# Transformer trunk: mLSTM and RG-LRU mixer, attention, and gated feed-forward layers

A Trainium2 kernel in Tile, and a series of changes to it. Each change is traced through the code, then its result is given.

The kernel streams weights in `raw` tiles, splits each into a high part `hi` (ACT) and a remainder `lo` (DVE), and multiplies both with split activations on PE into `acc` banks. `emit_step` runs one half-tile of weights per step, emits splits three steps ahead, and then calls `run_tasks` once, which advances generator tasks by one round each. Those tasks evacuate `acc`, build the norms, gates, scans and heads, and signal each other through `flags`; `take` and `give` admit one holder of the `mx` banks at a time. Tagged pools (`s8`, `m4`, `ev`, `acc`, `tp`, `mx`) hand a slot on when all accesses to its earlier tile are done, so a wait is harmless as long as what it waits for does not itself stand behind that wait.

## The inputs

The reference program's inputs, by name, type and shape:

~~~text
x: float32 [1, 256, 2048]
e_norm: float32 [1, 2048]
e_w_in: float32 [1, 2048, 5136]
e_gate_b: float32 [1, 16]
e_conv_w: float32 [1, 4, 1024]
e_conv_b: float32 [1, 1024]
e_rg_wa: float32 [1, 2, 8, 128, 128]
e_rg_ba: float32 [1, 2, 1024]
e_rg_wx: float32 [1, 2, 8, 128, 128]
e_rg_bx: float32 [1, 2, 1024]
e_rg_lam: float32 [1, 2, 1024]
e_head_g: float32 [1, 1024]
e_w_out: float32 [1, 2048, 2048]
o_norm: float32 [1, 2048]
o_w_qkv: float32 [1, 2048, 6144]
o_w_o: float32 [1, 2048, 2048]
f_norm: float32 [2, 2048]
f_w1: float32 [2, 2048, 5632]
f_w3: float32 [2, 2048, 5632]
f_w2: float32 [2, 5632, 2048]
final_norm: float32 [2048]
~~~

## The kernel

This version passes the check below.

~~~python
from contextlib import ExitStack
import numpy as np
import concourse.bass as bass
import concourse.tile as tile
from concourse import mybir
from concourse._compat import with_exitstack
F32 = mybir.dt.float32
F32R = mybir.dt.float32r
AF = mybir.ActivationFunctionType
ALU = mybir.AluOpType
PSUM = bass.MemoryType.PSUM
D = 2048
S = 256
P = 128
KB = D // P
CW = 512
NCD = D // CW
MH = 4
DK = 128
DV = 256
RB = 8
AH = 16
DH = 128
UPS = ((0, 6), (6, 11))
EPS = 1e-6
BIG = 1e30
G_E, G_F0, G_O, G_F1 = 0, 16, 32, 48
C_W, C_B = 64, 96
C_BA, C_BX, C_LAM, C_HG = 104, 120, 136, 152
C_N = 160
RAW_BUFS = 4
SPLIT_BUFS = 4
AHEAD = 3
SLOTS = 8
SLOT = 2064
EV_BUFS = 6
M4_BUFS = 6
CONC = 3
LAG = 1
WARM = 9
RS0 = 9
ORDER = "v0 x0 x1 q0 v1 q1 o0 o1 g0 g1"
class Chunk:
    def __init__(self, evac):
        self.acc = None
        self.at_once = getattr(evac, "at_once", False)
        self.evac = evac
@with_exitstack
def trunk_kernel(ctx: ExitStack, tc: tile.TileContext, a, out):
    nc = tc.nc
    V, A, PE, GP, SP = nc.vector, nc.scalar, nc.tensor, nc.gpsimd, nc.sync
    const = ctx.enter_context(tc.tile_pool(name="const", bufs=1))
    rawp = ctx.enter_context(tc.tile_pool(name="rawp", bufs=RAW_BUFS))
    whp = ctx.enter_context(tc.tile_pool(name="whp", bufs=SPLIT_BUFS))
    wlp = ctx.enter_context(tc.tile_pool(name="wlp", bufs=SPLIT_BUFS))
    evp = ctx.enter_context(tc.tile_pool(name="evp", bufs=EV_BUFS))
    s8p = ctx.enter_context(tc.tile_pool(name="s8p", bufs=SLOTS))
    m4p = ctx.enter_context(tc.tile_pool(name="m4p", bufs=M4_BUFS))
    rbp = ctx.enter_context(tc.tile_pool(name="rbp", bufs=2))
    smp = ctx.enter_context(tc.tile_pool(name="smp", bufs=6))
    accp = ctx.enter_context(tc.tile_pool(name="accp", bufs=4, space=PSUM))
    tpp = ctx.enter_context(tc.tile_pool(name="tpp", bufs=2, space=PSUM))
    mxp = ctx.enter_context(tc.tile_pool(name="mxp", bufs=2, space=PSUM))
    ctx.enter_context(tc.manual_schedule())
    def slot(shape, dt=F32, name="s8"):
        t = s8p.tile([P, SLOT], dt, tag="s8", name=name)
        n = int(np.prod(shape))
        v = t[:, :n]
        if len(shape) == 1:
            return v
        pat = {2: "p (a b) -> p a b", 3: "p (a b c) -> p a b c", 4: "p (a b c d) -> p a b c d"}[len(shape)]
        return v.rearrange(pat, **dict(zip("abcd"[1:], shape[1:])))
    def m4(shape, name="m4", dt=F32):
        t = m4p.tile([P, 1040], dt, tag="m4", name=name)
        n = int(np.prod(shape))
        return t[:, :n].rearrange("p (a b) -> p a b", b=shape[1])
    def ev(name="ev"):
        return evp.tile([P, CW], F32, tag="ev", name=name)
    def tp(name="tp"):
        return tpp.tile([P, 2, 256], F32, tag="tp", name=name)
    def mx(name="mx"):
        return mxp.tile([P, CW], F32, tag="mx", name=name)
    held = {"mx": False}
    def lag():
        for _ in range(LAG):
            yield
    def take():
        while held["mx"]:
            yield
        held["mx"] = True
    def give():
        held["mx"] = False
    def sm(n, name="sm"):
        t = smp.tile([P, 32], F32, tag="sm", name=name)
        return t[:, :n]
    def bcast(ap_dram, n):
        return bass.AP(tensor=ap_dram.tensor, offset=ap_dram.offset, ap=[[0, P], [1, n]])
    cpk = const.tile([P, C_N], F32, name="cpk")
    cst = const.tile([P, 3, P], F32, name="cst")
    ehr = const.tile([MH, MH, P], F32R, name="ehr")
    gbias = const.tile([P, 16], F32, name="gbias")
    ident, upper, lower = cst[:, 0, :], cst[:, 1, :], cst[:, 2, :]
    ones = const.tile([P, P], F32, name="ones")
    half = const.tile([P, 16], F32, name="half")
    hgh = const.tile([P, RB], F32, name="hgh")
    xT = const.tile([P, KB, 2, S], F32R, name="xT")
    def transpose(o, i, n=P):
        PE.transpose(o, i, ident[:n, :n])
    def power(dst, src, n):
        GP.tensor_tensor(dst, src, half[:, :n], op=ALU.pow)
    items = []
    steps = []
    x_in = {}
    def load_xT(k0, n):
        i, r = divmod(k0, 8)
        if i not in x_in:
            x_in[i] = slot((8, S), name="xin")
        SP.dma_start(x_in[i][:, r:r + n, :], a["xT"][:, k0:k0 + n, :])
    def use_xT(kb):
        src = x_in[kb // 8][:, kb % 8, :]
        g = cpk[:, G_E + kb:G_E + kb + 1]
        A.mul(xT[:, kb, 0, :], src, g)
        V.scalar_tensor_tensor(
            xT[:, kb, 1, :], src, g, xT[:, kb, 0, :].bitcast(F32), op0=ALU.mult, op1=ALU.subtract
        )
    def wload(src, n):
        def load(t):
            if n < 4:
                m = 2 if n else 1
                for k in range(0, 4, m):
                    load_xT(4 * n + k, m)
                    SP.dma_start(t[:, k:k + m, :], src[:, k:k + m, :])
                return
            SP.dma_start(t, src)
        return load
    loaded = {}
    pos = {"load": 0, "split": 0}
    def emit_load():
        i = pos["load"]
        if i < len(items):
            t = rawp.tile([P, 4, CW], F32, tag="raw", name="raw")
            items[i](t)
            loaded[i] = t
            pos["load"] += 1
    splits = {}
    def emit_split(s):
        st = steps[s]
        it = st["item"]
        raw = loaded[it][:, 2 * st["half"]:2 * st["half"] + 2, :]
        hi = whp.tile([P, 2, CW], F32R, tag="wh", name="wh")
        lo = wlp.tile([P, 2, CW], F32R, tag="wl", name="wl")
        for k in (0, 1) if s < 2 else (slice(0, 2),):
            if s < 2:
                use_xT(2 * s + k)
            elif s < KB // 2:
                use_xT(2 * s)
                use_xT(2 * s + 1)
            A.copy(hi[:, k], raw[:, k])
            V.tensor_tensor(lo[:, k], raw[:, k], hi[:, k].bitcast(F32), op=ALU.subtract)
        splits[s] = (hi, lo)
        if st["last_half"]:
            loaded.pop(it)
            emit_load()
    def add_unit(src, ch, kb0, first, last, act):
        items.append(wload(src, len(items)))
        it = len(items) - 1
        for h in range(2):
            steps.append({
                "item": it, "half": h, "last_half": h == 1, "ch": ch, "kb": kb0 + 2 * h, "act": act,
                "first": first and h == 0, "last": last and h == 1, "wide": False, "before": None,
            })
    def add_chunk(src, n_kg, act, evac, kgs=None):
        ch = Chunk(evac)
        for j, kg in enumerate(kgs or range(n_kg)):
            add_unit(src[kg], ch, 4 * kg, j == 0, j == n_kg - 1, act)
        return ch
    def add_blocks(units):
        for i in range(0, len(units), 2):
            pair = []
            for src, act, evac in units[i:i + 2]:
                items.append(wload(src, len(items)))
                pair.append((len(items) - 1, Chunk(evac), act))
            for h in range(2):
                for it, ch, act in pair:
                    steps.append({
                        "item": it, "half": h, "last_half": h == 1, "ch": ch, "kb": 8 * h, "act": act,
                        "first": h == 0, "last": h == 1, "wide": True, "before": None,
                    })
    urgent, queue, active = [], [], []
    def advance(lst):
        for g in list(lst):
            try:
                next(g)
            except StopIteration:
                lst.remove(g)
    def run_tasks():
        advance(urgent)
        while queue and len(active) < CONC:
            active.append(queue.pop(0))
        advance(active)
    flags = set()
    def until(flag):
        n = 0
        while flag not in flags:
            run_tasks()
            n += 1
            assert n < 10000, flag
    def narrow(st, hi, lo, toks):
        for j in range(2):
            x2 = st["act"](st["kb"] + j)
            f, e = st["first"] and j == 0, st["last"] and j == 1
            for t in toks:
                xh, xl = (x2[:, i, t * P:(t + 1) * P] for i in range(2))
                acc = st["ch"].acc[t]
                PE.matmul(acc, xh, hi[:, j, :], start=f, stop=False)
                PE.matmul(acc, xh, lo[:, j, :], start=False, stop=False)
                PE.matmul(acc, xl, hi[:, j, :], start=False, stop=e)
    def emit_step(s):
        st = steps[s]
        if st["before"]:
            st["before"]()
        for f in range(s, min(s + AHEAD + 1, len(steps))):
            if f not in splits and f >= pos["split"]:
                emit_split(f)
                pos["split"] = f + 1
        ch = st["ch"]
        hi, lo = splits.pop(s)
        if ch.acc is None:
            ch.acc = [accp.tile([P, CW], F32, tag="acc", name="acc") for _ in range(1 if st["wide"] else 2)]
        if st["wide"]:
            acc = ch.acc[0]
            wh, wl = (w.rearrange("p a (b f) -> p (a b) f", f=P) for w in (hi, lo))
            for j in range(8):
                x2 = st["act"](st["kb"] + j)
                f, e = st["first"] and j == 0, st["last"] and j == 7
                PE.matmul(acc, wh[:, j, :], x2.rearrange("p a b -> p (a b)"), start=f, stop=False)
                PE.matmul(acc[:, :S], wl[:, j, :], x2[:, 0, :], start=False, stop=e)
        else:
            narrow(st, hi, lo, (0, 1))
        run_tasks()
        if st["last"]:
            g = ch.evac(ch)
            if ch.at_once:
                next(g, None)
            urgent.append(g)
    def act_x(kb):
        return xT[:, kb]
    cur = {}
    def split2(dst, src):
        A.copy(dst[:, 0, :], src)
        V.tensor_tensor(dst[:, 1, :], src, dst[:, 0, :].bitcast(F32), op=ALU.subtract)
    def join(acc, dst):
        A.copy(dst, acc[:, S:])
        V.tensor_tensor(dst, acc[:, :S], dst, op=ALU.add)
    def rstd_rows(r):
        dg = ev("dg")
        for t in range(2):
            V.tensor_scalar(dg[:, t * P:(t + 1) * P], ident, r[:, t:t + 1], None, op0=ALU.mult)
        yield
        yield from lag()
        yield from take()
        ps = mx("rbp")
        for t in range(2):
            PE.matmul(ps[:, t * P:(t + 1) * P], ones, dg[:, t * P:(t + 1) * P], start=True, stop=True)
        yield
        rb = rbp.tile([P, S], F32, tag="rb", name="rb")
        V.tensor_copy(rb, ps[:, :S])
        give()
        cur["rB"] = rb
    def norm_evac(n, gains, ssq, xt, last=False):
        def gen(ch):
            c0 = (n % 2) * CW
            xs = [xt[n // 2][:, t, c0:c0 + CW] for t in range(2)]
            for t in range(2):
                V.tensor_tensor(xs[t], ch.acc[t], xs[t], op=ALU.add)
            for t in range(2):
                j = ev("sqj")
                A.activation(j, xs[t], AF.Square, accum_out=ssq[:, t, n:n + 1])
            ch.acc = None
            if last:
                yield
                for t in range(2):
                    V.tensor_tensor(xs[t], xs[t], cur["fg"][:, n * CW:(n + 1) * CW], op=ALU.mult)
                if n == NCD - 2:
                    cur["part"] = const.tile([P, 2], F32, name="ssq_part")
                    V.tensor_reduce(cur["part"], ssq[:, :, :NCD - 1], axis=mybir.AxisListType.X, op=ALU.add)
                    V.tensor_scalar(cur["part"], cur["part"], D * EPS, None, op0=ALU.add)
                return
            yield
            for p in range(2):
                if p and n < NCD - 1:
                    yield
                ps = tp("nT")
                for k in range(2):
                    f0 = (2 * p + k) * P
                    for t in range(2):
                        transpose(ps[:, k, t * P:(t + 1) * P], xs[t][:, f0:f0 + P])
                for k in range(2):
                    kb = 4 * n + 2 * p + k
                    g = cpk[:, gains + kb:gains + kb + 1]
                    A.mul(xT[:, kb, 0, :], ps[:, k, :], g)
                    V.scalar_tensor_tensor(
                        xT[:, kb, 1, :], ps[:, k, :], g, xT[:, kb, 0, :].bitcast(F32),
                        op0=ALU.mult, op1=ALU.subtract,
                    )
            flags.add(f"xT{gains}_{n}")
            if n == NCD - 1:
                r = const.tile([P, 2], F32, name=f"rstd{gains}")
                V.tensor_reduce(r, ssq, axis=mybir.AxisListType.X, op=ALU.add)
                V.tensor_scalar(r, r, 1.0 / D, EPS, op0=ALU.mult, op1=ALU.add)
                power(r, r, 2)
                yield
                yield from rstd_rows(r)
                cur["rstd"] = r
                flags.add(f"rstd{gains}")
        gen.at_once = n == NCD - 1
        return gen
    def act_norm(gains):
        def act(kb):
            until(f"xT{gains}_{kb // 4}")
            return act_x(kb)
        return act
    rg = {}
    def rg_block(b):
        def gen(ch):
            if b == 0:
                rg["xc"] = slot((RB, S), name="xc")
            xc = rg["xc"][:, b, :]
            e = ev("xr")
            xp = e[:, :260]
            V.memset(e[:, 0:2], 0.0)
            V.memset(e[:, 258:260], 0.0)
            while "rstd_e" not in flags:
                yield
            join(ch.acc[0], e[:, 2:258])
            ch.acc = None
            V.tensor_tensor(e[:, 2:258], e[:, 2:258], cur["rB"], op=ALU.mult)
            yield
            w = cpk[:, C_W + 4 * b:C_W + 4 * b + 4]
            A.activation(
                xc, xp[:, 2:258], AF.Identity, bias=cpk[:, C_B + b:C_B + b + 1], scale=w[:, 2:3],
            )
            for j in (0, 1, 3):
                V.scalar_tensor_tensor(xc, xp[:, j:j + S], w[:, j:j + 1], xc, op0=ALU.mult, op1=ALU.add)
            if b == RB - 1:
                queue.append(rg_scans())
            yield
        return gen
    def rg_scans():
        while "gates" not in flags:
            yield
        rg["h"] = slot((RB, S), name="rgh")
        wts = [rg_weights(0)]
        for c in range(RB // 2):
            if c + 1 < RB // 2:
                wts.append(rg_weights(c + 1))
            yield from rg_scan(c, wts.pop(0))
    def rg_weights(c):
        wt = m4((8, P), name="rgw")
        GP.dma_start(wt, a["rgw"][c])
        return wt.rearrange("p (k d b) f -> p k d b f", k=2, d=2)
    def rg_scan(c, wt):
        xc = rg["xc"][:, 2 * c:2 * c + 2, :]
        s1, s2 = slot((2, 2, 2, S), name="rg1"), slot((2, 2, 2, S), name="rg2")
        ta, tt = s1[:, 0], s1[:, 1]
        tx, te = s2[:, 0], s2[:, 1]
        for b in range(2):
            for d in range(2):
                q = 8 * d + 2 * c + b
                ps = tp("rgp").rearrange("p a b -> p (a b)")
                for k in range(2):
                    PE.matmul(ps[:, k * S:(k + 1) * S], wt[:, k, d, b, :], xc[:, b, :], start=True, stop=True)
                th = ev("tha")
                A.activation(th[:, :S], ps[:, :S], AF.Tanh, scale=0.5, bias=rg["hb"][:, q:q + 1])
                A.activation(tx[:, d, b, :], ps[:, S:], AF.Tanh, scale=0.5, bias=rg["hb"][:, 16 + q:17 + q])
                yield
                A.activation(ta[:, d, b, :], th[:, :S], AF.Exp, scale=rg["hc"][:, q:q + 1], bias=rg["hc"][:, q:q + 1])
                A.activation(tt[:, d, b, :], th[:, :S], AF.Tanh, scale=rg["nhc"][:, q:q + 1], bias=rg["nhc"][:, q:q + 1])
                V.scalar_tensor_tensor(tx[:, d, b, :], tx[:, d, b, :], 1.0, xc[:, b, :], op0=ALU.add, op1=ALU.mult)
        yield
        A.square(te, ta)
        V.scalar_tensor_tensor(tt, te, 1.0, tt, op0=ALU.add, op1=ALU.mult)
        yield
        A.activation(tt, tt, AF.Sqrt, scale=0.25)
        yield
        V.tensor_tensor(tx, tx, tt, op=ALU.mult)
        for b in range(2):
            V.tensor_tensor_scan(
                rg["h"][:, 2 * c + b, :], ta[:, 0, b, :], tx[:, 0, b, :], 0.0, op0=ALU.mult, op1=ALU.add
            )
        yield
        for b in range(2):
            V.tensor_tensor_scan(
                te[:, 1, b, ::-1], ta[:, 1, b, ::-1], tx[:, 1, b, ::-1], 0.0, op0=ALU.mult, op1=ALU.add
            )
        hs = rg["h"][:, 2 * c:2 * c + 2, :]
        V.tensor_tensor(hs, hs, te[:, 1], op=ALU.add)
        flags.add(f"rgh{c}")
        yield
    def gr_block(b):
        def gen(ch):
            if b % 4 == 0:
                rg["g"] = m4((4, S), "gr")
            t = rg["g"]
            g = t[:, b % 4, :]
            join(ch.acc[0], g)
            ch.acc = None
            V.tensor_tensor(g, g, cur["rB"], op=ALU.mult)
            yield
            if b % 4 < 3:
                return
            yield
            A.activation(t, t, AF.Gelu_apprx_tanh)
            yield
            b0 = b - 3
            while not {f"rgh{b0 // 2}", f"rgh{b0 // 2 + 1}"} <= flags:
                yield
            yt = ys["y", 8 + b0] = slot((4, 2, S), F32R, name="yb")
            V.tensor_tensor(t, t, rg["h"][:, b0:b0 + 4, :], op=ALU.mult)
            yield
            A.copy(yt[:, :, 0, :], t)
            yield
            V.tensor_tensor(yt[:, :, 1, :], t, yt[:, :, 0, :].bitcast(F32), op=ALU.subtract)
            for k in range(4):
                flags.add(f"y{8 + b0 + k}")
            yield
        return gen
    ml, ys = {}, {}
    def gates_task():
        rg["hb"] = const.tile([P, 32], F32, name="hb")
        V.tensor_scalar(rg["hb"], cpk[:, C_BA:C_BA + 32], 0.5, None, op0=ALU.mult)
        wg = cur.pop("wg")
        wgs = slot((KB, P), F32R, name="wgs")
        GP.memset(wgs.bitcast(F32), 0.0)
        while pos["split"] < 9:
            yield
        A.copy(wgs[:, :, :16], wg)
        V.tensor_tensor(wgs[:, :, 16:32], wg, wgs[:, :, :16].bitcast(F32), op=ALU.subtract)
        while pos["split"] < 12:
            yield
        yield from take()
        ps = mx("gp")
        for kb in range(KB):
            PE.matmul(ps, wgs[:, kb, :], act_x(kb).rearrange("p a b -> p (a b)"), start=kb == 0, stop=kb == KB - 1)
        yield
        e = ev("grow")
        grow = e[:32, :S]
        A.copy(e[:32, S:], ps[:32, S:])
        V.tensor_tensor(grow, ps[:32, :S], e[:32, S:], op=ALU.add)
        give()
        yield
        yield from lag()
        yield from take()
        gt = mx("gt")
        for t in range(2):
            transpose(gt[:, 32 * t:32 * t + 32], grow[:, t * P:(t + 1) * P], 32)
        yield
        gs = sm(32, "gs").rearrange("p (t j) -> p t j", t=2)
        gp = gt[:, :64].rearrange("p (t c j) -> p t c j", t=2, c=2)
        A.copy(gs, gp[:, :, 1, :])
        V.tensor_tensor(gs, gp[:, :, 0, :], gs, op=ALU.add)
        give()
        while "rstd_e" not in flags:
            yield
        g = const.tile([P, 2, 16], F32, name="gates")
        for t in range(2):
            V.scalar_tensor_tensor(g[:, t, :], gs[:, t, :], cur["rstd"][:, t:t + 1], gbias, op0=ALU.mult, op1=ALU.add)
        z = const.tile([P, 32], F32, name="lsz")
        V.tensor_copy(z[:, :16].rearrange("p (t j) -> p t j", t=2), g[:, :, 8:16])
        V.tensor_copy(z[:, 16:], cpk[:, C_LAM:C_LAM + 16])
        az = const.tile([P, 32], F32, name="lsa")
        V.scalar_tensor_tensor(az, z, -1.0, z, op0=ALU.mult, op1=ALU.max)
        A.activation(az, az, AF.Exp, scale=-1.0)
        A.activation(az, az, AF.Ln, bias=ones[:, 0:1])
        V.scalar_tensor_tensor(az, z, 0.0, az, op0=ALU.min, op1=ALU.subtract)
        rg["hc"] = const.tile([P, 16], F32, name="hc")
        rg["nhc"] = const.tile([P, 16], F32, name="nhc")
        V.tensor_scalar(rg["hc"], az[:, 16:], 4.0, None, op0=ALU.mult)
        V.tensor_scalar(rg["nhc"], az[:, 16:], -4.0, None, op0=ALU.mult)
        flags.add("gates")
        yield
        ls = az[:, :16].rearrange("p (t j) -> p t j", t=2)
        yield from lag()
        yield from take()
        fp = mx("fp")
        F = fp[:, :16].rearrange("p (t j) -> p t j", t=2)
        fw, bw = slice(0, 4), slice(4, 8)
        PE.matmul(F[:, 0, fw], upper, ls[:, 0, fw], start=True, stop=True)
        PE.matmul(F[:, 1, fw], ones, ls[:, 0, fw], start=True, stop=False)
        PE.matmul(F[:, 1, fw], upper, ls[:, 1, fw], start=False, stop=True)
        PE.matmul(F[:, 1, bw], lower, ls[:, 1, bw], start=True, stop=True)
        PE.matmul(F[:, 0, bw], ones, ls[:, 1, bw], start=True, stop=False)
        PE.matmul(F[:, 0, bw], lower, ls[:, 0, bw], start=False, stop=True)
        yield
        Fs = const.tile([P, 2, 8], F32, name="Fs")
        V.tensor_copy(Fs, F)
        give()
        nB = const.tile([P, 2, 8], F32, name="nB")
        V.tensor_tensor(nB, Fs, g[:, :, 0:8], op=ALU.subtract)
        ml["nB"] = nB
        yield
        yield from lag()
        yield from take()
        rp = mx("rp")
        for d in range(2):
            for t in range(2):
                transpose(rp[:4, d * S + t * P:d * S + (t + 1) * P], nB[:, t, 4 * d:4 * d + 4])
        yield
        rows = ev("nBrows")[:4, :].rearrange("p (d s) -> p d s", d=2)
        A.copy(rows, rp[:4, :].rearrange("p (d s) -> p d s", d=2))
        give()
        nM = ev("nMrows")[:4, :].rearrange("p (d s) -> p d s", d=2)
        nMs = m4((2, CW), "nMs", F32R)[:4]
        V.tensor_tensor_scan(nM[:, 0, :], rows[:, 0, :], rows[:, 0, :], BIG, op0=ALU.min, op1=ALU.min)
        V.tensor_tensor_scan(
            nM[:, 1, ::-1], rows[:, 1, ::-1], rows[:, 1, ::-1], BIG, op0=ALU.min, op1=ALU.min
        )
        nMf = nM.rearrange("p d s -> p (d s)")
        A.copy(nMs[:, 0, :], nMf)
        V.tensor_tensor(nMs[:, 1, :], nMf, nMs[:, 0, :].bitcast(F32), op=ALU.subtract)
        ml["nM"] = nMs
        yield
        yield from lag()
        yield from take()
        mp = mx("mp")
        for t in range(2):
            for d in range(2):
                o = 8 * t + 4 * d
                transpose(mp[:, o:o + 4], nM[:, d, t * P:(t + 1) * P], 4)
        yield
        em = const.tile([P, 2, 8], F32, name="em")
        V.tensor_tensor(em, mp[:, :16].rearrange("p (t j) -> p t j", t=2), Fs, op=ALU.subtract)
        give()
        A.activation(em, em, AF.Exp)
        ml["em"] = em
        flags.add("mprep")
        yield
    def qk_block(i, h):
        def gen(ch):
            if i == 0 and h == 0:
                ml["qk"] = slot((2, MH, S), name="qkT")
            while "rstd_e" not in flags:
                yield
            dst = ml["qk"][:, i, h, :]
            join(ch.acc[0], dst)
            ch.acc = None
            V.scalar_tensor_tensor(
                dst, dst, 1.0 if i else DK ** -0.5, cur["rB"], op0=ALU.mult, op1=ALU.mult
            )
            flags.add(f"qk{h}_{i}")
            if i == 1:
                queue.append(ml_head(h))
                if h % 2:
                    queue.append(ml_out(h // 2))
            yield
        return gen
    def v_chunk(i):
        def gen(ch):
            if i == 0:
                ml["v"] = slot((2, MH, DV + 2), name="v")
                V.memset(ml["v"][:, :, :, DV:], 1.0)
            while "rstd_t" not in flags:
                yield
            for t in range(2):
                A.mul(
                    ml["v"][:, t, 2 * i:2 * i + 2, :DV],
                    ch.acc[t].rearrange("p (h e) -> p h e", h=2), cur["rstd"][:, t:t + 1],
                )
            ch.acc = None
            flags.add(f"v{i}")
            yield
        return gen
    def ml_head(h):
        yield
        yield from lag()
        while not {"mprep", f"qk{h}_0", f"qk{h}_1", f"v{h // 2}"} <= flags:
            yield
        qk, v, nB, nM, em = ml["qk"], ml["v"], ml["nB"], ml["nM"], ml["em"]
        yield from take()
        ps = mx("qkp")
        for s in range(2):
            PE.matmul(ps[:, s * S:(s + 1) * S], qk[:, 1, h, s * P:(s + 1) * P], qk[:, 0, h, :], start=True, stop=True)
        mb = mx("nMb").rearrange("p (d s) -> p d s", d=2)
        for i in range(2):
            PE.matmul(mb.rearrange("p d s -> p (d s)"), ehr[:, h, :], nM[:, i, :], start=i == 0, stop=i == 1)
        yield
        q6 = m4((6, P), "q6")
        w6 = m4((6, P), "w6")
        p4 = ps.rearrange("p (a b) -> p a b", b=P)
        for d, m in ((0, upper), (1, lower)):
            V.tensor_tensor(
                q6[:, 3 * d:3 * d + 3:2, :], p4[:, 0::3, :], m[:, None, :].to_broadcast([P, 2, P]), op=ALU.mult
            )
            A.copy(q6[:, 3 * d + 1, :], p4[:, 1 + d, :])
        w = w6.rearrange("p a b -> p (a b)")
        def args(o, n, d, t0, s):
            V.tensor_scalar(
                w[:, o:o + n], mb[:, d, t0:t0 + n], nB[:, s, 4 * d + h:4 * d + h + 1], 0.0,
                op0=ALU.subtract, op1=ALU.min,
            )
        args(0, 256, 0, 0, 0)
        args(256, 128, 0, 128, 1)
        args(384, 128, 1, 0, 0)
        args(512, 256, 1, 0, 1)
        give()
        yield
        A.activation(w, w, AF.Exp)
        yield
        V.tensor_tensor(w6, w6, q6, op=ALU.mult)
        yield
        yield from lag()
        yield from lag()
        if h == 0:
            ml["ss"] = const.tile([P, 2, MH], F32, name="mss")
            ml["h"] = slot((2, MH, DV), name="hacc")
        for d in range(2):
            for t in range(2):
                yield from take()
                num = mx("num")[:, :DV + 1]
                pairs = [(3 * d + 2 * t, t)]
                if t != d:
                    pairs.append((3 * d + 1, d))
                for j, (blk, s) in enumerate(pairs):
                    PE.matmul(num, w6[:, blk, :], v[:, s, h, :DV + 1], start=j == 0, stop=j == len(pairs) - 1)
                yield
                r = sm(2, "den")
                V.tensor_scalar(
                    r[:, 0:1], num[:, DV:], -1.0, em[:, t, 4 * d + h:4 * d + h + 1], op0=ALU.mult, op1=ALU.max
                )
                V.tensor_tensor(r[:, 1:2], r[:, 0:1], num[:, DV:], op=ALU.max)
                V.reciprocal(r[:, 1:2], r[:, 1:2])
                hd = ml["h"][:, t, h, :]
                if d == 0:
                    A.mul(hd, num[:, :DV], r[:, 1:2])
                else:
                    V.scalar_tensor_tensor(hd, num[:, :DV], r[:, 1:2], hd, op0=ALU.mult, op1=ALU.add)
                give()
                yield from lag()
        for t in range(2):
            j = ev("sqj")
            A.activation(j[:, :DV], ml["h"][:, t, h, :], AF.Square, accum_out=ml["ss"][:, t, h:h + 1])
        flags.add(f"mh{h}")
        yield
    def ml_out(c):
        while not {f"mh{2 * c}", f"mh{2 * c + 1}", f"go{c}"} <= flags:
            yield
        rs = sm(4, "mrs").rearrange("p (a b) -> p a b", a=2)
        V.tensor_scalar(rs, ml["ss"][:, :, 2 * c:2 * c + 2], 1.0 / DV, EPS, op0=ALU.mult, op1=ALU.add)
        rsf = rs.rearrange("p a b -> p (a b)")
        power(rsf, rsf, 4)
        yield
        yt = slot((4, 2, S), F32R, name="ya")
        ys["y", 4 * c] = yt
        es = []
        for t in range(2):
            y = ev("ya")
            for k in range(2):
                h = 2 * c + k
                V.scalar_tensor_tensor(
                    y[:, k * DV:(k + 1) * DV], ml["h"][:, t, h, :], rs[:, t, k:k + 1],
                    ml["go"][:, t, h * DV:(h + 1) * DV], op0=ALU.mult, op1=ALU.mult,
                )
            es.append(y)
        yield
        yield from lag()
        for p in range(2):
            ps = tp("yT")
            for k in range(2):
                for t in range(2):
                    f0 = (2 * p + k) * P
                    transpose(ps[:, k, t * P:(t + 1) * P], es[t][:, f0:f0 + P])
            for k in range(2):
                kb = 2 * p + k
                g = hgh[:, 4 * c + kb:4 * c + kb + 1]
                A.mul(yt[:, kb, 0, :], ps[:, k, :], g)
                V.scalar_tensor_tensor(
                    yt[:, kb, 1, :], ps[:, k, :], g, yt[:, kb, 0, :].bitcast(F32), op0=ALU.mult, op1=ALU.subtract
                )
                flags.add(f"y{4 * c + 2 * p + k}")
            yield
    def o_chunk(c):
        def gen(ch):
            if c == 0:
                ml["go"] = slot((2, 1024), name="go")
                ml["ro"] = const.tile([P, 2], F32, name="ro")
                V.tensor_scalar(ml["ro"], cur["rstd"], 0.5, None, op0=ALU.mult)
            go = ml["go"][:, :, c * CW:(c + 1) * CW]
            for t in range(2):
                A.activation(go[:, t, :], ch.acc[t], AF.Tanh, scale=ml["ro"][:, t:t + 1])
            ch.acc = None
            yield
            V.tensor_scalar(go, go, 1.0, None, op0=ALU.add)
            flags.add(f"go{c}")
            yield
        return gen
    def act_y(kb):
        until(f"y{kb}")
        return ys["y", kb // 4 * 4][:, kb % 4]
    xt = []
    def load_x():
        for i in range(2):
            t = slot((2, 1024), name="xres")
            GP.dma_start(t, a["x"][:, :, i * 1024:(i + 1) * 1024])
            xt.append(t)
    at = {}
    def att_qk(i, h):
        def gen(ch):
            e = ev("aqk")
            t = e[:, :S]
            while f"rstd{G_O}" not in flags:
                yield
            if i == 0:
                ab = ev("abias")
                GP.dma_start(ab[:, :384], a["abias"][:, h, :])
                at["bias", h] = ab
                at["qk", h] = m4((4, S), "aqk", F32R)
            join(ch.acc[0], t)
            ch.acc = None
            V.scalar_tensor_tensor(t, t, 1.0 if i else -(DH ** -0.5), cur["rB"], op0=ALU.mult, op1=ALU.mult)
            split2(at["qk", h][:, 2 * i:2 * i + 2, :], t)
            if i == 1:
                queue.append(att_head(h))
            yield
        return gen
    def att_v(g):
        def gen(ch):
            t_v = slot((2, 2, CW), F32R, "av")
            while f"rstd{G_O}" not in flags:
                yield
            for t in range(2):
                r = cur["rstd"][:, t:t + 1]
                A.mul(t_v[:, 0, t, :], ch.acc[t], r)
                V.scalar_tensor_tensor(
                    t_v[:, 1, t, :], ch.acc[t], r, t_v[:, 0, t, :].bitcast(F32), op0=ALU.mult, op1=ALU.subtract
                )
            ch.acc = None
            at["v", g] = t_v
            yield
        return gen
    def mm3(o, lhs, rhs, start, stop):
        PE.matmul(o, lhs[0], rhs[0], start=start, stop=False)
        PE.matmul(o, lhs[0], rhs[1], start=False, stop=False)
        PE.matmul(o, lhs[1], rhs[0], start=False, stop=stop)
    def att_head(h):
        qk, v, ab = at.pop(("qk", h)), at["v", h // 4], at.pop(("bias", h))
        if h % 4 == 0:
            at["o", h // 4] = slot((4, 2, S), F32R, name="oT")
        yield
        yield from lag()
        yield from take()
        ps = mx("asc")
        for t in range(2):
            tk = slice(t * P, (t + 1) * P)
            mm3(ps[:, t * S:(t + 1) * S], (qk[:, 0, tk], qk[:, 1, tk]), (qk[:, 2, :], qk[:, 3, :]), True, True)
        yield
        sn = ev("asn")
        st = sm(6, "ast")
        for t in range(2):
            V.tensor_tensor_reduce(
                sn[:, t * S:(t + 1) * S], ps[:, t * S:(t + 1) * S], ab[:, P - t * P:P - t * P + S],
                1.0, 3e38, op0=ALU.add, op1=ALU.min, accum_out=st[:, t:t + 1],
            )
            A.activation(
                sn[:, t * S:(t + 1) * S], sn[:, t * S:(t + 1) * S], AF.Exp, scale=-1.0, bias=st[:, t:t + 1],
                accum_out=st[:, 2 + t:3 + t],
            )
        give()
        V.reciprocal(st[:, 4:6], st[:, 2:4])
        for t in range(2):
            V.tensor_scalar(
                sn[:, t * S:(t + 1) * S], sn[:, t * S:(t + 1) * S], st[:, 4 + t:5 + t], None, op0=ALU.mult
            )
        yield
        yield from lag()
        pt = tp("apT")
        for k in range(2):
            for t in range(2):
                transpose(pt[:, k, t * P:(t + 1) * P], sn[:, t * S + k * P:t * S + (k + 1) * P])
        pv = m4((2, CW), "apv", F32R)
        split2(pv, pt.rearrange("p a b -> p (a b)"))
        yield
        yield from lag()
        yield from take()
        po = mx("apo")
        hs = slice(h % 4 * DH, h % 4 * DH + DH)
        for k in range(2):
            ks = slice(k * S, (k + 1) * S)
            mm3(po[:, :S], (v[:, 0, k, hs], v[:, 1, k, hs]), (pv[:, 0, ks], pv[:, 1, ks]), k == 0, k == 1)
        yield
        split2(at["o", h // 4][:, h % 4], po[:, :S])
        give()
        flags.add(f"ao{h}")
        yield
    def act_o(kb):
        until(f"ao{kb}")
        return at["o", kb // 4][:, kb % 4]
    def ffn(l, gains, nxt):
        st = {}
        act = act_norm(gains)
        def up1(f):
            def gen(ch):
                st["e", f] = e = ev("up")
                while f"rstd{gains}" not in flags:
                    yield
                t = e[:, :S]
                join(ch.acc[0], t)
                ch.acc = None
                V.tensor_tensor(t, t, cur["rB"], op=ALU.mult)
                A.activation(t, t, AF.Silu)
                flags.add(f"up{l}_{f}")
                yield
            return gen
        def up3(f, f0):
            def gen(ch):
                while f"up{l}_{f}" not in flags:
                    yield
                e = st.pop(("e", f))
                t = e[:, S:]
                join(ch.acc[0], t)
                ch.acc = None
                V.tensor_tensor(t, t, cur["rB"], op=ALU.mult)
                if (f - f0) % 4 == 0:
                    st["h", f] = slot((4, 2, S), F32R, name="hT")
                V.tensor_tensor(t, t, e[:, :S], op=ALU.mult)
                split2(st["h", f - (f - f0) % 4][:, (f - f0) % 4], t)
                flags.add(f"h{l}_{f}")
                yield
            return gen
        def act_h(kb):
            until(f"h{l}_{kb}")
            return st["h", kb // 4 * 4][:, kb % 4]
        for hidx, (c0, c1) in enumerate(UPS):
            units = []
            for f in range(4 * c0, 4 * c1):
                units += [(a["w1"][l, f], act, up1(f)), (a["w3"][l, f], act, up3(f, 4 * c0))]
            add_blocks(units)
            if hidx == 1:
                ssq = const.tile([P, 2, NCD], F32, name=f"ssq{l}")
            for n in range(NCD):
                if hidx == 0:
                    def evac(ch, n=n):
                        c_ = (n % 2) * CW
                        for t in range(2):
                            dst = xt[n // 2][:, t, c_:c_ + CW]
                            V.tensor_tensor(dst, ch.acc[t], dst, op=ALU.add)
                        ch.acc = None
                        yield
                else:
                    evac = norm_evac(n, nxt, ssq, xt, last=nxt < 0)
                add_chunk(a["w2"][l, n], c1 - c0, act_h, evac, kgs=range(c0, c1))
        return ssq
    V.memset(ones, 1.0)
    A.dma_start(cpk, a["cpk"])
    A.copy(half[:, :2], ones[:, :2])
    GP.memset(half, -0.5)
    warm = mx("warm")
    for _ in range(WARM):
        PE.matmul(warm[:, :P], ones, ones, start=True, stop=True)
    def more_consts():
        while pos["split"] < 24:
            yield
        V.tensor_scalar(hgh, cpk[:, C_HG:C_HG + RB], 0.5, None, op0=ALU.mult)
        A.copy(ehr.rearrange("p a b -> p (a b)"), cur.pop("ehot"))
    def first_rstd():
        sums = ev("xss")[:, :S]
        while pos["split"] < RS0:
            yield
        for i in range(2):
            x = x_in.pop(i)
            A.square(x, x)
            yield
            for h in (4, 2):
                V.tensor_tensor(x[:, :h, :], x[:, :h, :], x[:, h:2 * h, :], op=ALU.add)
            if i == 0:
                V.tensor_tensor(sums, x[:, 0, :], x[:, 1, :], op=ALU.add)
            else:
                for h in range(2):
                    V.tensor_tensor(sums, sums, x[:, h, :], op=ALU.add)
        yield
        yield from lag()
        yield from take()
        ps = mx("xss")
        for t in range(2):
            PE.matmul(ps[:, t:t + 1], sums[:, t * P:(t + 1) * P], ones[:, 0:1], start=True, stop=True)
        yield
        r = const.tile([P, 2], F32, name="rstd_e")
        V.tensor_scalar(r, ps[:, :2], 1.0 / D, EPS, op0=ALU.mult, op1=ALU.add)
        give()
        power(r, r, 2)
        cur["rstd"] = r
        flags.add("rstd_t")
        yield
        yield from rstd_rows(r)
        flags.add("rstd_e")
    def part(p):
        n = int(p[-1]) if p[-1].isdigit() else 0
        if p[0] == "v":
            add_chunk(a["w_v"][n], 4, act_x, v_chunk(n))
        elif p[0] == "o":
            add_chunk(a["w_og"][n], 4, act_x, o_chunk(n))
        elif p[0] == "x":
            add_blocks([(a["w_xr"][b], act_x, rg_block(b)) for b in range(4 * n, 4 * n + 4)])
        elif p[0] == "q":
            add_blocks([(a["w_qk"][4 * i + h], act_x, qk_block(i, h)) for h in (2 * n, 2 * n + 1) for i in range(2)])
        elif p[0] == "g":
            add_blocks([(a["w_gr"][b], act_x, gr_block(b)) for b in range(4 * n, 4 * n + 4)])
    for p in ORDER.split():
        part(p)
    def out_proj(w, gains, act, name, order):
        ssq = const.tile([P, 2, NCD], F32, name=name)
        chs = [Chunk(norm_evac(n, gains, ssq, xt)) for n in range(NCD)]
        flat = [kg for kgs in order for kg in kgs]
        for kgs in order:
            for n in range(2):
                for kg in kgs:
                    add_unit(w[n, kg], chs[n], 4 * kg, kg == flat[0], kg == flat[-1], act)
        for n in range(2, NCD):
            for kg in range(4):
                add_unit(w[n, kg], chs[n], 4 * kg, kg == 0, kg == 3, act)
    first = len(steps)
    out_proj(a["w_out"], G_F0, act_y, "ssq_o0", ((0, 2), (3,), (1,)))
    steps[first + 8]["before"] = load_x
    ffn(0, G_F0, G_O)
    act = act_norm(G_O)
    for g in range(4):
        add_chunk(a["w_av"][g], 4, act, att_v(g))
        add_blocks([(a["w_aqk"][16 * i + 4 * g + h], act, att_qk(i, 4 * g + h)) for h in range(4) for i in range(2)])
    out_proj(a["w_o"], G_F1, act_o, "ssq_o1", ((0, 1, 2), (3,)))
    ssq = ffn(1, G_F1, -1)
    def load_fg():
        cur["fg"] = slot((D,), name="fg")
        GP.dma_start(cur["fg"], bcast(a["final_norm"], D))
    steps[-90]["before"] = load_fg
    for _ in range(RAW_BUFS):
        emit_load()
    wg = cur["wg"] = m4((KB, 16), "wg")
    SP.dma_start(wg, a["wg"])
    SP.dma_start(cst, a["cst"])
    SP.dma_start(gbias, bcast(a["gate_b"], 16))
    ehot = cur["ehot"] = ev("ehot")[:MH, :]
    SP.dma_start(ehot, a["ehot"].rearrange("p a b -> p (a b)"))
    urgent.append(more_consts())
    urgent.append(first_rstd())
    queue.append(gates_task())
    tail = AHEAD + 1
    for s in range(len(steps) - tail):
        emit_step(s)
    while urgent or active or queue:
        run_tasks()
    for s in range(pos["split"], len(steps)):
        emit_split(s)
    n = NCD - 1
    ch = steps[-1]["ch"]
    ends = [splits.pop(s) for s in range(len(steps) - tail, len(steps))]
    r = const.tile([P, 2], F32, name="rstd_f")
    for t in range(2):
        for st, (hi, lo) in zip(steps[-tail:], ends):
            narrow(st, hi, lo, (t,))
        xs = xt[n // 2][:, t, CW:]
        V.tensor_tensor(xs, ch.acc[t], xs, op=ALU.add)
        A.activation(ev("sqj"), xs, AF.Square, accum_out=ssq[:, t, n:n + 1])
        o = ev("out")
        V.tensor_tensor(o, xs, cur["fg"][:, n * CW:], op=ALU.mult)
        rt = r[:, t:t + 1]
        V.tensor_scalar(rt, ssq[:, t, n:n + 1], cur["part"][:, t:t + 1], 1.0 / D, op0=ALU.add, op1=ALU.mult)
        power(rt, rt, 1)
        rows = slice(t * P, (t + 1) * P)
        V.tensor_scalar(xt[0][:, t, :], xt[0][:, t, :], rt, None, op0=ALU.mult)
        SP.dma_start(out[rows, :2 * CW], xt[0][:, t, :])
        A.mul(xt[1][:, t, :CW], xt[1][:, t, :CW], rt)
        A.dma_start(out[rows, 2 * CW:3 * CW], xt[1][:, t, :CW])
        V.tensor_scalar(o, o, rt, None, op0=ALU.mult)
        SP.dma_start(out[rows, 3 * CW:], o)
def tiled(w):
    k, n = w.shape
    return np.ascontiguousarray(w.reshape(k // 512, 4, P, n // CW, CW).transpose(3, 0, 2, 1, 4))
def blocks(w):
    n = w.shape[1]
    return np.ascontiguousarray(w.reshape(KB, P, n // P, P).transpose(2, 1, 0, 3)).reshape(n // P, P, 4, CW)
def per_partition(v):
    return v.reshape(-1, P).T
def constants():
    i = np.arange(P)
    cst = np.stack([i[:, None] == i, i[:, None] <= i, i[:, None] >= i], 1).astype(np.float32)
    ehot = np.zeros((MH, MH, P), np.float32)
    for h in range(MH):
        ehot[h, h] = 1.0
    d = np.abs(i[:, None] + P - np.arange(384))
    n = (d <= 64).astype(int) + (d % 4 == 0) + (d % 16 == 0)
    slopes = np.exp2(np.float32(-8.0) * np.arange(1, AH + 1, dtype=np.float32) / np.float32(AH))
    pen = slopes[:, None, None] * d.astype(np.float32)
    ab = np.where(n > 0, pen - np.log(np.maximum(n, 1)).astype(np.float32), np.float32(BIG))
    return cst, ehot, np.ascontiguousarray(ab.transpose(1, 0, 2).astype(np.float32))
def arrange(x, e_norm, e_w_in, e_gate_b, e_conv_w, e_conv_b, e_rg_wa, e_rg_ba, e_rg_wx, e_rg_bx,
            e_rg_lam, e_head_g, e_w_out, o_norm, o_w_qkv, o_w_o, f_norm, f_w1, f_w3, f_w2, final_norm):
    c = np.ascontiguousarray
    w = e_w_in[0]
    q, k, v, o, g, xr, gr = np.split(w, np.cumsum([512, 512, 1024, 1024, 16, 1024])[:6], axis=1)
    perm = np.r_[0:4, 8:12, 4:8, 12:16]
    cst, ehot, ab = constants()
    cpk = np.concatenate(
        [per_partition(e_norm[0]), per_partition(f_norm[0]), per_partition(o_norm[0]), per_partition(f_norm[1]),
         e_conv_w[0].reshape(4, RB, P).transpose(2, 1, 0).reshape(P, 32), per_partition(e_conv_b[0]),
         per_partition(e_rg_ba[0].reshape(-1)), per_partition(e_rg_bx[0].reshape(-1)),
         per_partition(e_rg_lam[0].reshape(-1)), per_partition(e_head_g[0])], axis=1)
    rgw = np.stack([e_rg_wa[0], e_rg_wx[0]]).reshape(2, 2, RB // 2, 2, P, P)
    return {
        "xT": c(x[0].T.reshape(KB, P, S).transpose(1, 0, 2)),
        "x": c(x[0].reshape(2, P, D).transpose(1, 0, 2)),
        "w_v": tiled(v), "w_xr": blocks(xr), "w_qk": blocks(np.concatenate([q, k], axis=1)),
        "w_og": tiled(o), "w_gr": blocks(gr),
        "wg": c(g[:, perm].reshape(KB, P, 16).transpose(1, 0, 2)),
        "gate_b": c(e_gate_b[0][perm]),
        "cpk": c(cpk), "cst": cst, "ehot": ehot, "abias": ab,
        "rgw": c(rgw.transpose(2, 4, 0, 1, 3, 5)).reshape(RB // 2, P, 8, P),
        "w_out": tiled(e_w_out[0]),
        "w_av": tiled(o_w_qkv[0][:, 2 * D:]), "w_aqk": blocks(o_w_qkv[0][:, :2 * D]),
        "w_o": tiled(o_w_o[0]),
        "w1": np.stack([blocks(f_w1[l]) for l in range(2)]),
        "w3": np.stack([blocks(f_w3[l]) for l in range(2)]),
        "w2": np.stack([tiled(f_w2[l]) for l in range(2)]),
        "final_norm": c(final_norm),
    }
def kernel(**inputs):
    import concourse.bacc as _bacc
    from concourse.bass_utils import run_bass_kernel_spmd as _run
    arrays = arrange(**{k: np.asarray(v) for k, v in inputs.items()})
    nc = _bacc.Bacc("TRN2", target_bir_lowering=False, num_devices=1)
    maps, aps = {}, {}
    for name, v in arrays.items():
        maps[f"in_{name}"] = v
        aps[name] = nc.dram_tensor(f"in_{name}", v.shape, mybir.dt.from_np(v.dtype), kind="ExternalInput").ap()
    out = nc.dram_tensor("out_0", (S, D), F32, kind="ExternalOutput").ap()
    with tile.TileContext(nc) as tc:
        trunk_kernel(tc, aps, out)
    r = _run(nc, [maps], core_ids=[0])
    return r.results[0]["out_0"].reshape(1, S, D)
~~~

## The check

Each version is built for the chip and then run in the instruction-level simulator with its race detector on. The run must end, and the outputs must be finite and agree with the reference within bounds. A version can fail by a data race (a PSUM bank conflict among them), a semaphore race, a deadlock, NaN or inf, wrong values, a read of memory that it has not written, or a refusal by the build. The simulator fills memory that was never written with NaN and refuses most reads of bytes that still belong to an earlier tile. Tile gives a tile its slot at its first write; tiles of one tag take their slots in the order in which the code first writes them, while other ready work may be reordered; a deadlock over slots is found when the kernel is built.

## Change 1, to the kernel above

~~~diff
--- before.py
+++ after.py
@@ -26,18 +26,18 @@
 BIG = 1e30
 G_E, G_F0, G_O, G_F1 = 0, 16, 32, 48
 C_W, C_B = 64, 96
-C_BA, C_BX, C_LAM, C_HG = 104, 120, 136, 152
-C_N = 160
+C_BA, C_BX, C_LAM = 104, 120, 136
+C_N = 152
 RAW_BUFS = 4
 SPLIT_BUFS = 4
 AHEAD = 3
 SLOTS = 8
 SLOT = 2064
 EV_BUFS = 6
-M4_BUFS = 6
+M4_BUFS = 5
 CONC = 3
 LAG = 1
-WARM = 9
+WARM = 13
 RS0 = 9
 ORDER = "v0 x0 x1 q0 v1 q1 o0 o1 g0 g1"
 class Chunk:
@@ -102,7 +102,7 @@
     ident, upper, lower = cst[:, 0, :], cst[:, 1, :], cst[:, 2, :]
     ones = const.tile([P, P], F32, name="ones")
     half = const.tile([P, 16], F32, name="half")
-    hgh = const.tile([P, RB], F32, name="hgh")
+    hgh = const.tile([P, 1024], F32, name="hgh")
     xT = const.tile([P, KB, 2, S], F32R, name="xT")
     def transpose(o, i, n=P):
         PE.transpose(o, i, ident[:n, :n])
@@ -429,7 +429,8 @@
     def gates_task():
         rg["hb"] = const.tile([P, 32], F32, name="hb")
         V.tensor_scalar(rg["hb"], cpk[:, C_BA:C_BA + 32], 0.5, None, op0=ALU.mult)
-        wg = cur.pop("wg")
+        wg = m4((KB, 16), "wg")
+        GP.dma_start(wg, a["wg"])
         wgs = slot((KB, P), F32R, name="wgs")
         GP.memset(wgs.bitcast(F32), 0.0)
         while pos["split"] < 9:
@@ -635,7 +636,6 @@
                 else:
                     V.scalar_tensor_tensor(hd, num[:, :DV], r[:, 1:2], hd, op0=ALU.mult, op1=ALU.add)
                 give()
-                yield from lag()
         for t in range(2):
             j = ev("sqj")
             A.activation(j[:, :DV], ml["h"][:, t, h, :], AF.Square, accum_out=ml["ss"][:, t, h:h + 1])
@@ -669,13 +669,11 @@
                 for t in range(2):
                     f0 = (2 * p + k) * P
                     transpose(ps[:, k, t * P:(t + 1) * P], es[t][:, f0:f0 + P])
+            A.copy(yt[:, 2 * p:2 * p + 2, 0, :], ps)
+            V.tensor_tensor(
+                yt[:, 2 * p:2 * p + 2, 1, :], ps, yt[:, 2 * p:2 * p + 2, 0, :].bitcast(F32), op=ALU.subtract
+            )
             for k in range(2):
-                kb = 2 * p + k
-                g = hgh[:, 4 * c + kb:4 * c + kb + 1]
-                A.mul(yt[:, kb, 0, :], ps[:, k, :], g)
-                V.scalar_tensor_tensor(
-                    yt[:, kb, 1, :], ps[:, k, :], g, yt[:, kb, 0, :].bitcast(F32), op0=ALU.mult, op1=ALU.subtract
-                )
                 flags.add(f"y{4 * c + 2 * p + k}")
             yield
     def o_chunk(c):
@@ -684,12 +682,18 @@
                 ml["go"] = slot((2, 1024), name="go")
                 ml["ro"] = const.tile([P, 2], F32, name="ro")
                 V.tensor_scalar(ml["ro"], cur["rstd"], 0.5, None, op0=ALU.mult)
-            go = ml["go"][:, :, c * CW:(c + 1) * CW]
+            es = []
             for t in range(2):
-                A.activation(go[:, t, :], ch.acc[t], AF.Tanh, scale=ml["ro"][:, t:t + 1])
+                e = ev("oe")
+                A.activation(e, ch.acc[t], AF.Tanh, scale=ml["ro"][:, t:t + 1])
+                es.append(e)
             ch.acc = None
             yield
-            V.tensor_scalar(go, go, 1.0, None, op0=ALU.add)
+            for t in range(2):
+                V.scalar_tensor_tensor(
+                    ml["go"][:, t, c * CW:(c + 1) * CW], es[t], 1.0, hgh[:, c * CW:(c + 1) * CW],
+                    op0=ALU.add, op1=ALU.mult,
+                )
             flags.add(f"go{c}")
             yield
         return gen
@@ -857,10 +861,17 @@
     for _ in range(WARM):
         PE.matmul(warm[:, :P], ones, ones, start=True, stop=True)
     def more_consts():
+        GP.dma_start(cst, a["cst"])
+        GP.dma_start(gbias, bcast(a["gate_b"], 16))
+        ehot = ev("ehot")[:MH, :]
+        GP.dma_start(ehot, a["ehot"].rearrange("p a b -> p (a b)"))
+        while pos["split"] < 16:
+            yield
+        GP.dma_start(hgh, bcast(a["head_g"], 1024))
         while pos["split"] < 24:
             yield
-        V.tensor_scalar(hgh, cpk[:, C_HG:C_HG + RB], 0.5, None, op0=ALU.mult)
-        A.copy(ehr.rearrange("p a b -> p (a b)"), cur.pop("ehot"))
+        V.tensor_scalar(hgh, hgh, 0.5, None, op0=ALU.mult)
+        A.copy(ehr.rearrange("p a b -> p (a b)"), ehot)
     def first_rstd():
         sums = ev("xss")[:, :S]
         while pos["split"] < RS0:
@@ -933,12 +944,6 @@
     steps[-90]["before"] = load_fg
     for _ in range(RAW_BUFS):
         emit_load()
-    wg = cur["wg"] = m4((KB, 16), "wg")
-    SP.dma_start(wg, a["wg"])
-    SP.dma_start(cst, a["cst"])
-    SP.dma_start(gbias, bcast(a["gate_b"], 16))
-    ehot = cur["ehot"] = ev("ehot")[:MH, :]
-    SP.dma_start(ehot, a["ehot"].rearrange("p a b -> p (a b)"))
     urgent.append(more_consts())
     urgent.append(first_rstd())
     queue.append(gates_task())
@@ -1002,7 +1007,7 @@
         [per_partition(e_norm[0]), per_partition(f_norm[0]), per_partition(o_norm[0]), per_partition(f_norm[1]),
          e_conv_w[0].reshape(4, RB, P).transpose(2, 1, 0).reshape(P, 32), per_partition(e_conv_b[0]),
          per_partition(e_rg_ba[0].reshape(-1)), per_partition(e_rg_bx[0].reshape(-1)),
-         per_partition(e_rg_lam[0].reshape(-1)), per_partition(e_head_g[0])], axis=1)
+         per_partition(e_rg_lam[0].reshape(-1))], axis=1)
     rgw = np.stack([e_rg_wa[0], e_rg_wx[0]]).reshape(2, 2, RB // 2, 2, P, P)
     return {
         "xT": c(x[0].T.reshape(KB, P, S).transpose(1, 0, 2)),
@@ -1011,6 +1016,7 @@
         "w_og": tiled(o), "w_gr": blocks(gr),
         "wg": c(g[:, perm].reshape(KB, P, 16).transpose(1, 0, 2)),
         "gate_b": c(e_gate_b[0][perm]),
+        "head_g": c(e_head_g[0]),
         "cpk": c(cpk), "cst": cst, "ehot": ehot, "abias": ab,
         "rgw": c(rgw.transpose(2, 4, 0, 1, 3, 5)).reshape(RB // 2, P, 8, P),
         "w_out": tiled(e_w_out[0]),
~~~

The change applies the head gain by column in `o_chunk` from a broadcast `hgh`, moves constant loads into tasks on the GpSimd queue, drops a lag in `ml_head`, and resizes `M4_BUFS` and `WARM`. Two things are to be checked: whether five `m4` slots free up in the order later tiles claim them, and whether `hgh` holds the halved gain, column by column, before `o_chunk` reads it.

Before head 1, `nMs`, `rgw` 0 and 1, and head 0's `q6` and `w6` fill five `m4` slots. `rgw` 2 takes the slot of `rgw` 0, and head 1's `q6` that of head 0's `q6`, both already read. Head 1's `w6`, first written by DVE in round 35, finds `nMs`, `rgw` 1 and 2, head 0's `w6` and its own `q6`, and waits for the last `rgw` 1 matmul, emitted in round 37. PE gets there with splits 36 and 37, which DVE received in steps 33 and 34, a `tp` slot that ACT frees, and for `num` the slot of `qkp`, whose readers precede `args`. Nothing on that path needs the stalled write, so it ends.

`bcast(a["head_g"], 1024)` puts feature j's gain in column j of every partition. The load is emitted in step 12 and the halving in step 20; `o_chunk` reads `hgh` after step 55, with the same `c * CW` columns as `go`. The 4,064 bytes `hgh` gains are covered by the dropped 4,160-byte `m4` buffer.

Verdict: it passes the check.

Result: the version passed the check.

## Change 2, to the kernel above

~~~diff
--- before.py
+++ after.py
@@ -609,7 +609,6 @@
         V.tensor_tensor(w6, w6, q6, op=ALU.mult)
         yield
         yield from lag()
-        yield from lag()
         if h == 0:
             ml["ss"] = const.tile([P, 2, MH], F32, name="mss")
             ml["h"] = slot((2, MH, DV), name="hacc")
~~~

The change removes one of two consecutive `lag()` waits in `ml_head`, so the `take()` for the `num` matmuls is reached a task round sooner after the `w6` product. Two things are to be checked: whether the first writes of `hacc` and later `s8` tiles still follow the last reads that free their slots, and whether each `num` tile claims an `mx` slot whose earlier readers are already emitted.

`hacc` is first written by `A.mul(hd, num[:, :DV], r[:, 1:2])`. By then the flags `mprep` and `qk` have put the last reads of both `xin` tiles and `wgs` behind it. Open in `s8` are `v`, `xc`, `qkT`, `rgh` and one `rg1`/`rg2` pair, so `hacc` is the seventh of eight. The next pair is claimed only after `rg_scan` has emitted every read of the last. `go` is the eighth, in round 56. The first `ya` waits on `go0`, not on the heads, and is written in round 60; `xc` has its last read in round 56, since `rg_scan` never calls `take`. Each claim follows the reads that free its slot.

`num` is requested only after `yield from take()`. `qkp` and `nMb` are read by the masks, the `A.copy` and `args` before their `give()`, and each `num` is read by `r` and `hd` before its own. Every other task that takes `mx` likewise reads before it gives. One holder at a time and two slots mean a `num` waits only on readers already emitted, whatever the number of lags.

Verdict: it passes the check.

Result: the version passed the check.

## Change 3, to the kernel above

~~~diff
--- before.py
+++ after.py
@@ -71,7 +71,7 @@
         pat = {2: "p (a b) -> p a b", 3: "p (a b c) -> p a b c", 4: "p (a b c d) -> p a b c d"}[len(shape)]
         return v.rearrange(pat, **dict(zip("abcd"[1:], shape[1:])))
     def m4(shape, name="m4", dt=F32):
-        t = m4p.tile([P, 1040], dt, tag="m4", name=name)
+        t = m4p.tile([P, 1024], dt, tag="m4", name=name)
         n = int(np.prod(shape))
         return t[:, :n].rearrange("p (a b) -> p a b", b=shape[1])
     def ev(name="ev"):
@@ -95,15 +95,15 @@
         return t[:, :n]
     def bcast(ap_dram, n):
         return bass.AP(tensor=ap_dram.tensor, offset=ap_dram.offset, ap=[[0, P], [1, n]])
-    cpk = const.tile([P, C_N], F32, name="cpk")
+    gbias = const.tile([P, 16], F32, name="gbias")
+    half = const.tile([P, 16], F32, name="half")
+    cpk = const.tile([P, 192], F32, name="cpk")[:, :C_N]
     cst = const.tile([P, 3, P], F32, name="cst")
     ehr = const.tile([MH, MH, P], F32R, name="ehr")
-    gbias = const.tile([P, 16], F32, name="gbias")
     ident, upper, lower = cst[:, 0, :], cst[:, 1, :], cst[:, 2, :]
     ones = const.tile([P, P], F32, name="ones")
-    half = const.tile([P, 16], F32, name="half")
-    hgh = const.tile([P, RB], F32, name="hgh")
     xT = const.tile([P, KB, 2, S], F32R, name="xT")
+    hgh = const.tile([P, 16], F32, name="hgh")[:, :RB]
     def transpose(o, i, n=P):
         PE.transpose(o, i, ident[:n, :n])
     def power(dst, src, n):
@@ -309,9 +309,10 @@
                 V.tensor_reduce(r, ssq, axis=mybir.AxisListType.X, op=ALU.add)
                 V.tensor_scalar(r, r, 1.0 / D, EPS, op0=ALU.mult, op1=ALU.add)
                 power(r, r, 2)
-                yield
-                yield from rstd_rows(r)
                 cur["rstd"] = r
+                if gains == G_O:
+                    yield
+                    yield from rstd_rows(r)
                 flags.add(f"rstd{gains}")
         gen.at_once = n == NCD - 1
         return gen
@@ -551,7 +552,7 @@
             if i == 1:
                 queue.append(ml_head(h))
                 if h % 2:
-                    queue.append(ml_out(h // 2))
+                    urgent.append(ml_out(h // 2))
             yield
         return gen
     def v_chunk(i):
@@ -797,43 +798,54 @@
     def ffn(l, gains, nxt):
         st = {}
         act = act_norm(gains)
-        def up1(f):
+        def up1(c):
             def gen(ch):
-                st["e", f] = e = ev("up")
                 while f"rstd{gains}" not in flags:
                     yield
-                t = e[:, :S]
-                join(ch.acc[0], t)
+                es = []
+                for t in range(2):
+                    e = ev("up")
+                    A.activation(e, ch.acc[t], AF.Silu, scale=cur["rstd"][:, t:t + 1])
+                    es.append(e)
                 ch.acc = None
-                V.tensor_tensor(t, t, cur["rB"], op=ALU.mult)
-                A.activation(t, t, AF.Silu)
-                flags.add(f"up{l}_{f}")
+                st["e", c] = es
+                flags.add(f"up{l}_{c}")
                 yield
             return gen
-        def up3(f, f0):
+        def up3(c):
             def gen(ch):
-                while f"up{l}_{f}" not in flags:
+                while f"up{l}_{c}" not in flags:
                     yield
-                e = st.pop(("e", f))
-                t = e[:, S:]
-                join(ch.acc[0], t)
+                es = st.pop(("e", c))
+                for t in range(2):
+                    V.scalar_tensor_tensor(
+                        es[t], ch.acc[t], cur["rstd"][:, t:t + 1], es[t], op0=ALU.mult, op1=ALU.mult
+                    )
                 ch.acc = None
-                V.tensor_tensor(t, t, cur["rB"], op=ALU.mult)
-                if (f - f0) % 4 == 0:
-                    st["h", f] = slot((4, 2, S), F32R, name="hT")
-                V.tensor_tensor(t, t, e[:, :S], op=ALU.mult)
-                split2(st["h", f - (f - f0) % 4][:, (f - f0) % 4], t)
-                flags.add(f"h{l}_{f}")
                 yield
+                yield from lag()
+                h = st["h", c] = slot((4, 2, S), F32R, name="hT")
+                for p in range(2):
+                    ps = tp("hTp")
+                    for k in range(2):
+                        f0 = (2 * p + k) * P
+                        for t in range(2):
+                            transpose(ps[:, k, t * P:(t + 1) * P], es[t][:, f0:f0 + P])
+                    A.copy(h[:, 2 * p:2 * p + 2, 0, :], ps)
+                    V.tensor_tensor(
+                        h[:, 2 * p:2 * p + 2, 1, :], ps, h[:, 2 * p:2 * p + 2, 0, :].bitcast(F32), op=ALU.subtract
+                    )
+                    for k in range(2):
+                        flags.add(f"h{l}_{4 * c + 2 * p + k}")
+                    yield
             return gen
         def act_h(kb):
             until(f"h{l}_{kb}")
-            return st["h", kb // 4 * 4][:, kb % 4]
+            return st["h", kb // 4][:, kb % 4]
         for hidx, (c0, c1) in enumerate(UPS):
-            units = []
-            for f in range(4 * c0, 4 * c1):
-                units += [(a["w1"][l, f], act, up1(f)), (a["w3"][l, f], act, up3(f, 4 * c0))]
-            add_blocks(units)
+            for c in range(c0, c1):
+                add_chunk(a["w1"][l, c], 4, act, up1(c))
+                add_chunk(a["w3"][l, c], 4, act, up3(c))
             if hidx == 1:
                 ssq = const.tile([P, 2, NCD], F32, name=f"ssq{l}")
             for n in range(NCD):
@@ -1016,8 +1028,8 @@
         "w_out": tiled(e_w_out[0]),
         "w_av": tiled(o_w_qkv[0][:, 2 * D:]), "w_aqk": blocks(o_w_qkv[0][:, :2 * D]),
         "w_o": tiled(o_w_o[0]),
-        "w1": np.stack([blocks(f_w1[l]) for l in range(2)]),
-        "w3": np.stack([blocks(f_w3[l]) for l in range(2)]),
+        "w1": np.stack([tiled(f_w1[l]) for l in range(2)]),
+        "w3": np.stack([tiled(f_w3[l]) for l in range(2)]),
         "w2": np.stack([tiled(f_w2[l]) for l in range(2)]),
         "final_norm": c(final_norm),
     }
~~~

The change computes the FFN up projections in token-major chunks and transposes their product into `hT`, makes `norm_evac` build `rB` only for `G_O`, makes `ml_out` urgent, and rearranges constants. Two things are to be checked: whether every remaining reader of `cur["rB"]` gets its own norm's row, and whether the `ev` and `acc` tiles of `up1` and `up3` are released before later chunks need their slots.

`up1` and `up3` now scale by `cur["rstd"]`, which leaves `rg_block`, `gr_block`, `qk_block` and `att_qk` as readers of `cur["rB"]`. The first three wait on `rstd_e`, or run after it, and `act_y` makes the output projection wait for their products. The next row is built after step 375, the last `w2` step of layer 0. `att_qk` waits for `rstd{G_O}`, added after `rstd_rows` has set the new row. Each reader gets its own norm. `cur["rstd"]` is replaced only after the previous norm's chunks are evacuated.

A `w1` or `w3` chunk takes eight steps and two of four `acc` slots. Layer 0 runs `w1` chunk 0 in steps 112 to 119, and `up1` reads its banks in step 120's round, with `rstd{G_F0}` set in step 112's. `w1` chunk 1 claims those banks at step 128. `up3` reads its own banks in that step's round, ahead of the claim at step 136. The two `ev` tiles live from step 120 to the transposes of step 131, and the next pair starts at 136, so two of six are held.

Verdict: it passes the check.

Result: the version passed the check.

## Change 4, on top of change 3

~~~diff
--- before.py
+++ after.py
@@ -32,7 +32,7 @@
 SPLIT_BUFS = 4
 AHEAD = 3
 SLOTS = 8
-SLOT = 2064
+SLOT = 2112
 EV_BUFS = 6
 M4_BUFS = 6
 CONC = 3
~~~

The change enlarges `SLOT` from 2064 to 2112 elements, which widens each of the eight `s8` buffers and alters nothing else. Two things are to be checked: whether the pools with the wider `s8` buffers still fit in the SBUF bytes usable per partition, and whether every view that `slot` returns covers only elements its own task writes before they are read.

Eight `s8` buffers of 2112 × 4 = 8,448 bytes take 67,584 bytes. `rawp` takes 32,768, `whp` and `wlp` 16,384 each, `evp` 12,288, six `m4` buffers of 4,096 take 24,576, `rbp` 2,048 and `smp` 768: 172,800 in all. In `const`, the tiles made at the top, with `cpk` at 192 columns and `hgh` at 16, are 37,824 bytes, and the later small ones, padded to 32 bytes, are 1,216. The sum is 211,840 of about 212,800 usable bytes, so the pools fit.

`slot` returns `t[:, :n]` with `n` the product of the shape. The largest is `v`, 2 × 4 × 258 = 2064; every other view is at most 2048. Columns 2064 to 2111 are addressed by no line. Inside the views, `v` gets its two extra columns from `V.memset` and the rest from `A.mul` before the flag `v{i}`. `wgs` is cleared whole, `te` is filled by `A.square(te, ta)`, and other tasks read `qkT`, `rgh`, `go` and `hT` behind flags added after their writes. Claims keep their order and number, and each view is written before it is read.

Verdict: it passes the check.

Result: the version passed the check.

## Change 5, on top of change 4

~~~diff
--- before.py
+++ after.py
@@ -80,16 +80,18 @@
         return tpp.tile([P, 2, 256], F32, tag="tp", name=name)
     def mx(name="mx"):
         return mxp.tile([P, CW], F32, tag="mx", name=name)
-    held = {"mx": False}
+    held = {"mx": False, "free": 0}
+    clock = {"step": 0}
     def lag():
         for _ in range(LAG):
             yield
     def take():
-        while held["mx"]:
+        while held["mx"] or clock["step"] < held["free"]:
             yield
         held["mx"] = True
     def give():
         held["mx"] = False
+        held["free"] = clock["step"] + 2
     def sm(n, name="sm"):
         t = smp.tile([P, 32], F32, tag="sm", name=name)
         return t[:, :n]
@@ -194,6 +196,7 @@
             except StopIteration:
                 lst.remove(g)
     def run_tasks():
+        clock["step"] += 1
         advance(urgent)
         while queue and len(active) < CONC:
             active.append(queue.pop(0))
~~~

The change adds a step counter, advanced in `run_tasks`, and makes `take` wait until two counts after the last `give`. Two things are to be checked: whether the counter advances in every loop that can leave a task waiting in `take`, and whether `att_head` keeps pace with `att_qk`, so that `aqk` and `abias` tiles are read before their `m4` and `ev` slots are claimed again.

`emit_step`, `until` and the closing `while urgent or active or queue` all call `run_tasks`, so the counter always advances and no wait in `take` is endless. `att_qk` belongs to steps after 376; the stall comes long before them.

One round runs per step. `gates_task` takes `mx` in round 8 and gives in 9, so `first_rstd` takes in 11 and gives in 12. `gates_task` takes for `gt` in 14 and gives in 15. `rstd_rows` then takes in 17, and `rstd_e` is added in round 18.

The four blocks of `x0` hold all four `acc` slots, and `rg_block` emits `join` only after `rstd_e`. Step 16's first matmul needs an `acc` slot, so PE stops. Step 17 puts split 20's `A.copy(hi[:, k], raw[:, k])` on ACT ahead of any `join`. It needs a `wh` slot; the four belong to splits 16 to 19, whose matmuls are the stopped one or stand behind it. With `tc.manual_schedule()` entered, ACT is taken to run in emission order, and it is strict FIFO (the Trainium skill, TensorE page). PE waits for ACT, ACT for PE, and later `raw` loads wait for the unreached splits.

Verdict: it deadlocks.

Result: the version deadlocked.

~~~text
DeadlockException: Deadlock detected!
Tile acc_582 (needed by I-583, InstMatmult from kernel.py::239) is waiting for a slot of tag 'acc' (without tag= or offset=, a tile's tag is its name) of pool 'accp' (bufs=4); all of that tag's slots are held by acc_361, acc_401, acc_476, acc_505.
Tile wh_602 (needed by I-604, InstTensorCopy from kernel.py::160) is waiting for a slot of tag 'wh' (without tag= or offset=, a tile's tag is its name) of pool 'whp' (bufs=4); all of that tag's slots are held by wh_501, wh_525, wh_548, wh_576.
Tile raw_679 (needed by I-680, InstDMACopy from kernel.py::136) is waiting for a slot of tag 'raw' (without tag= or offset=, a tile's tag is its name) of pool 'rawp' (bufs=4); all of that tag's slots are held by raw_445, raw_474, raw_552, raw_580.
[cut]
~~~

## Change 6, on top of change 1

~~~diff
--- before.py
+++ after.py
@@ -34,10 +34,10 @@
 SLOTS = 8
 SLOT = 2064
 EV_BUFS = 6
-M4_BUFS = 5
+M4_BUFS = 6
 CONC = 3
 LAG = 1
-WARM = 13
+WARM = 9
 RS0 = 9
 ORDER = "v0 x0 x1 q0 v1 q1 o0 o1 g0 g1"
 class Chunk:
@@ -610,7 +610,6 @@
         V.tensor_tensor(w6, w6, q6, op=ALU.mult)
         yield
         yield from lag()
-        yield from lag()
         if h == 0:
             ml["ss"] = const.tile([P, 2, MH], F32, name="mss")
             ml["h"] = slot((2, MH, DV), name="hacc")
~~~

The change returns `M4_BUFS` to six and `WARM` to nine, and removes the one remaining extra `lag()` before the `num` matmuls in `ml_head`. Two things are to be checked: whether `ml_head` asking for `num` one round sooner keeps slot claims behind the reads that free them, and whether six `m4` buffers fit in SBUF beside the 1024-column `hgh` and the other pools.

`num` still stands behind `yield from take()`, and every `mx` tile is read before its holder's `give()`. `hacc` joins `v`, `xc`, `qkT`, `rgh` and one `rg1`/`rg2` pair as the seventh of eight `s8` tiles. Emitting the loop earlier leaves these claims behind the reads that free them.

`hgh` is `[P, 1024]`, 4,096 bytes. With `xT` 32,768, `ehr` 2,048, `cst` 1,536, `cpk` 608 and `ones` 512, `const` has 41,568 bytes. `gbias`, `half`, `hb`, `gates`, `lsz`, `lsa`, `hc`, `nhc`, `Fs`, `nB`, `em`, `mss`, `ro` and the norm tiles add at least 1,176 even without padding: 42,744. Next come `rawp` 32,768, `whp` and `wlp` 16,384 each, `evp` 12,288, `s8p` 66,048, and six `m4` buffers of 4,160, or 24,960.

These total 211,576 bytes. Of the about 208 KiB usable per partition on the Trainium skill's SBUF page, at most about 1,200 bytes remain. `m4p` itself is placed, but `rbp`, entered after it, needs two buffers of 256 × 4 bytes, 2,048 in all. It does not fit, and the build stops there.

Verdict: the build refuses it.

Result: the version was refused by the build.

~~~text
ValueError: Not enough space for pool "rbp" with 2 kb per partition, max_allocated=0 in MemoryType.SB. There was 1.0625 kb per partition left
  Pool allocated at kernel.py:59
  line 1040, in kernel: trunk_kernel(tc, aps, out)
~~~
